# A change to a kernel

A Trainium2 kernel in Tile for eight cores. Each change is traced through the code before it is run; then its result is given, and at the end why.

## The inputs

From the reference program:

~~~python
D_MODEL = 1024
BATCH = 1
SEQ = 512
DEPTH = 1
MEM_LEN = 256
MIX_WIDTH = 768
N_BRANCHES = 3
RNN_BLOCKS = 8
RNN_BLOCK = MIX_WIDTH // RNN_BLOCKS
RNN_CONV = 4
LRU_C = 8.0
GLA_HEADS = 4
GLA_DK = MIX_WIDTH // 2 // GLA_HEADS
GLA_DV = MIX_WIDTH // GLA_HEADS
GLA_LOW_RANK = 16
GLA_NORMALIZER = 16.0
GLA_CHUNK = 64
MEM_HEADS = 4
MEM_HEAD_DIM = MIX_WIDTH // MEM_HEADS
D_FF = 3 * D_MODEL
FFN_CONV = 3
EPS = 1e-6
IN_SPLITS = (MIX_WIDTH, GLA_HEADS * GLA_DK, GLA_HEADS * GLA_DK, GLA_HEADS * GLA_DV,
             GLA_HEADS * GLA_DV, GLA_LOW_RANK, MEM_HEADS * MEM_HEAD_DIM, N_BRANCHES * D_MODEL)
N_IN = sum(IN_SPLITS)
kernel_name = "hybrid_rglru_gla_memxattn_convffn"
~~~

The reference program's inputs, by name, type and shape, before any split over the cores:

~~~text
x: bfloat16 [1, 512, 1024]
mem: bfloat16 [1, 256, 1024]
norm_mix: bfloat16 [1, 1024]
w_in: bfloat16 [1, 1024, 6928]
rnn_conv_w: bfloat16 [1, 4, 768]
rnn_conv_b: bfloat16 [1, 768]
rg_w_a: bfloat16 [1, 8, 96, 96]
rg_b_a: bfloat16 [1, 8, 96]
rg_w_x: bfloat16 [1, 8, 96, 96]
rg_b_x: bfloat16 [1, 8, 96]
rg_lambda: bfloat16 [1, 768]
gla_w_decay: bfloat16 [1, 16, 384]
gla_b_decay: bfloat16 [1, 384]
gla_norm: bfloat16 [1, 768]
mem_norm: bfloat16 [1, 1024]
w_mem_kv: bfloat16 [1, 1024, 1536]
w_branch: bfloat16 [1, 3, 768, 1024]
w_out: bfloat16 [1, 1024, 1024]
norm_ffn: bfloat16 [1, 1024]
w_up: bfloat16 [1, 1024, 6144]
ffn_conv_w: bfloat16 [1, 3, 6144]
ffn_conv_b: bfloat16 [1, 6144]
w_down: bfloat16 [1, 3072, 1024]
final_norm: bfloat16 [1024]
~~~

## The kernel

This version passes the check below.

~~~python
import concourse.bass as bass
import concourse.tile as tile
from concourse import mybir
BF = mybir.dt.bfloat16
F32 = mybir.dt.float32
A = mybir.AluOpType
ACT = mybir.ActivationFunctionType
ALL8 = ("core_a", "core_b", "hbm")
EPS = 1e-6
ET = mybir.EngineType
NLE = "natural_log_exp_and_others"
EXPO = "exp_and_others"
GELU = "gelu_apprx_tanh_and_others"
def input_shard_spec():
    return {
        "rnn_conv_w": (None, None, ALL8),
        "rnn_conv_b": (None, ALL8),
        "rg_w_a": (None, ALL8, None, None),
        "rg_b_a": (None, ALL8, None),
        "rg_w_x": (None, ALL8, None, None),
        "rg_b_x": (None, ALL8, None),
        "rg_lambda": (None, ALL8),
        "gla_w_decay": (None, None, ("core_a", "core_b")),
        "gla_b_decay": (None, ("core_a", "core_b")),
        "gla_norm": (None, ALL8),
        "w_branch": (None, None, None, ALL8),
        "w_out": (None, None, ALL8),
        "norm_ffn": (None, ALL8),
        "w_down": (None, None, ALL8),
        "final_norm": (ALL8,),
    }
def kernel(tc, ins, outs):
    nc = tc.nc
    out = outs[0]
    x = ins["x"]
    mem = ins["mem"]
    w_in = ins["w_in"]
    w_kv = ins["w_mem_kv"]
    w_up = ins["w_up"]
    sp, act, dve, pool, pe = nc.sync, nc.scalar, nc.vector, nc.gpsimd, nc.tensor
    pid_s = sp.partition_id()
    pid_g = pool.partition_id()
    half_off = (pe.partition_id() % 2) * 256
    half2 = (dve.partition_id() % 2) * 2
    with (
        tc.sbuf_pool(name="w", bufs=1) as wp,
        tc.psum_pool(name="ps", bufs=8) as pp,
    ):
        def T(shape, dt, name, tag=None, bufs=None):
            kw = {}
            if tag:
                kw["tag"] = tag
            if bufs:
                kw["bufs"] = bufs
            return wp.tile(shape, dt, name=name, **kw)
        def PS(name):
            return pp.tile([128, 512], F32, name=name, tag="mm")
        ga = T([96, 8, 512], BF, "ga")
        gb = T([96, 8, 512], BF, "gb")
        gc = T([96, 8, 2, 256], BF, "gc")
        gm = [T([128, 8, 256], BF, f"gm{s}") for s in range(2)]
        gx = [T([128, 8, 260], BF, f"gx{s}") for s in range(2)]
        gact = [[T([128, 8, 256], BF, f"gact{s}{j}") for j in range(3)] for s in range(2)]
        gy = [T([128, 8, 260], BF, f"gy{s}") for s in range(2)]
        recv = [ga, gb, gc, *gm, *gx, *gact[0], *gact[1], *gy]
        with (
            tc.collective(
                replica_groups=[list(range(8))],
                shared_outs=[t[:] for t in recv],
                sems=len(recv),
            ) as cc,
            tc.manual_schedule(engines={ET.PE, ET.Activation, ET.DVE, ET.Pool, ET.SP}),
        ):
            sem_of = {id(t): s for t, s in zip(recv, cc.sems)}
            def gather(dst, src):
                s = sem_of[id(dst)]
                pat = "R p f -> S p R f" if len(dst.shape) == 3 else "R p a f -> S p R a f"
                inc = cc.remote_dma_broadcast_einops(dst[:], src, remote_sem=s, repeat=pat)
                cc.wait_inc(s, inc, acquire=[dst[:]])
            act.preload_act_table_set(NLE)
            ident = T([128, 128], BF, "ident")
            pool.memset(ident[:], 0.0)
            pool.affine_select(out=ident[:], in_=ident[:], compare_op=A.not_equal, fill=1.0, base=0,
                               pattern=[[-1, 128]], channel_multiplier=1)
            ones = T([128, 128], BF, "ones")
            dve.memset(ones[:], 1.0)
            cst = T([128, 4], F32, "cst")
            dve.memset(cst[:, 0:1], EPS)
            dve.memset(cst[:, 1:2], 1.0)
            dve.memset(cst[:, 2:3], 1e-30)
            dve.memset(cst[:, 3:4], -1.3862943611198906)
            c_eps, c_one, c_tiny, c_lnq = (cst[:, i:i + 1] for i in range(4))
            mhalf = T([128, 2], F32, "mhalf")
            dve.memset(mhalf[:], -0.5)
            rmask = T([96, 8, 64], F32, "rmask", tag="tR")
            dve.memset(rmask[:], 1.0)
            dve.memset(rmask[:, :, 0:1], 0.0)
            zz = T([112, 3 + 512], BF, "zz")
            dve.memset(zz[0:96, 0:3], 0.0)
            def pload(shape, dt, name, src, sub=None):
                t = T(shape, dt, name)
                pool.dma_start(out=t[:] if sub is None else sub(t), in_=src)
                return t
            nmix_f = pload([128, 8], F32, "nmix_f", ins["norm_mix"][0].rearrange("(k p) -> p k", p=128))
            wdec = pload([112, 96], BF, "wdec", ins["gla_w_decay"][0], lambda t: t[96:112, :])
            bdec_f = pload([96, 1], F32, "bdec_f", ins["gla_b_decay"][0].unsqueeze(1))
            rcw_f = pload([96, 4], F32, "rcw_f", ins["rnn_conv_w"][0].rearrange("k c -> c k"))
            rcb_f = pload([96, 1], F32, "rcb_f", ins["rnn_conv_b"][0].unsqueeze(1))
            rlam_f = pload([96, 1], F32, "rlam_f", ins["rg_lambda"][0].unsqueeze(1))
            rga = pload([96, 96], BF, "rga", ins["rg_w_a"][0, 0])
            rgx = pload([96, 96], BF, "rgx", ins["rg_w_x"][0, 0])
            rba_f = pload([96, 1], F32, "rba_f", ins["rg_b_a"][0, 0].unsqueeze(1))
            rbx_f = pload([96, 1], F32, "rbx_f", ins["rg_b_x"][0, 0].unsqueeze(1))
            nmem_f = pload([128, 8], F32, "nmem_f", ins["mem_norm"][0].rearrange("(k p) -> p k", p=128))
            gln_f = pload([96, 1], F32, "gln_f", ins["gla_norm"][0].unsqueeze(1))
            nffn_f = pload([128, 1], F32, "nffn_f", ins["norm_ffn"][0].unsqueeze(1))
            fcw_f = T([128, 2, 3, 3], F32, "fcw_f")
            fcb_f = T([128, 2, 3], F32, "fcb_f")
            xt = T([128, 4, 1024], BF, "xt", tag="tA")
            for j in range(4):
                sp.dma_start(out=xt[:, j, :], in_=x[0, j * 128:(j + 1) * 128, :])
            memt = T([128, 2, 1024], BF, "memt", tag="tG")
            def kcols(src, c0, n):
                return src[0, :, bass.ds(c0, n)].rearrange("(k p) n -> p k n", p=128)
            def wcols(name, src, c0, n):
                t = T([128, 8, n], BF, name)
                sp.dma_start(out=t[:], in_=kcols(src, c0, n))
                return t
            head = pid_s // 2
            other = pid_s + 1 - 2 * (pid_s % 2)
            wrd = T([128, 8, 112], BF, "wrd")
            sp.dma_start(out=wrd[:, :, 0:96], in_=kcols(w_in, pid_s * 96, 96))
            sp.dma_start(out=wrd[:, :, 96:112], in_=w_in[0, :, 3072:3088].rearrange("(k p) n -> p k n", p=128))
            wk = wcols("wk", w_in, head * 96 + 1152, 96)
            wq = wcols("wq", w_in, head * 96 + 768, 96)
            wv = T([128, 8, 2, 96], BF, "wv")
            sp.dma_start(out=wv[:, :, 0, :], in_=kcols(w_in, pid_s * 96 + 1536, 96))
            sp.dma_start(out=wv[:, :, 1, :], in_=kcols(w_in, other * 96 + 1536, 96))
            for j in range(2):
                sp.dma_start(out=memt[:, j, :], in_=mem[0, j * 128:(j + 1) * 128, :])
            wg = wcols("wg", w_in, pid_s * 96 + 2304, 96)
            wkv = T([128, 8, 2, 192], BF, "wkv", tag="tW")
            for e in range(2):
                sp.dma_start(out=wkv[:, :, e, :], in_=kcols(w_kv, head * 192 + 768 * e, 192))
            wmq = wcols("wmq", w_in, head * 192 + 3088, 192)
            wgt = [wcols(f"wgt{n}", w_in, pid_s * 128 + (3856 + 1024 * n), 128) for n in range(3)]
            wb = T([96, 3, 8, 128], BF, "wb")
            for n in (0, 1, 2):
                sp.dma_start(out=wb[:, n], in_=ins["w_branch"][0, n].rearrange("(r p) d -> p r d", p=96))
            xc = T([128, 4, 128], BF, "xc")
            sp.dma_start(out=xc[:], in_=x[0, :, bass.ds(pid_s * 128, 128)].rearrange("(j p) d -> p j d", p=128))
            wo = T([128, 8, 128], BF, "wo")
            sp.dma_start(out=wo[:], in_=ins["w_out"][0].rearrange("(k p) d -> p k d", p=128))
            wu = T([128, 8, 2, 384], BF, "wu")
            for gv in range(2):
                sp.dma_start(out=wu[:, :, gv, :], in_=kcols(w_up, pid_s * 384 + 3072 * gv, 384))
            wd = T([128, 8, 3, 128], BF, "wd", tag="tW")
            sp.dma_start(out=wd[:], in_=ins["w_down"][0].rearrange("(r p j) d -> p r j d", p=128, j=3))
            junk_a = T([128, 1024], BF, "junk_a")
            junk_v = T([128, 1024], BF, "junk_v", tag="tJ")
            def stat(eng, src, j, ssq):
                if eng is act:
                    act.activation(junk_a[:], src[:, j, :], ACT.Square, accum_out=ssq[:, j:j + 1])
                else:
                    dve.scalar_tensor_tensor(junk_v[:], src[:, j, :], 1.0, src[:, j, :], A.mult, A.mult,
                                             accum_out=ssq[:, j:j + 1])
            def rstd_small(rst, ssq):
                act.activation(rst, ssq, ACT.Ln, bias=c_eps, scale=1.0 / 1024)
                act.activation(rst, rst, ACT.Exp, scale=-0.5)
            def scaled(eng, dst, src, sc):
                if eng is act:
                    act.mul(dst, src, sc)
                else:
                    dve.tensor_scalar(dst, src, sc, None, A.mult)
            hT = T([128, 8, 512], BF, "hT", tag="tB")
            ssqx = T([128, 4], F32, "ssqx")
            rstx = T([128, 4], F32, "rstx")
            ones_f = T([128, 128], F32, "ones_f")
            dve.memset(ones_f[:], 1.0)
            banks = [PS(f"trx{k}") for k in range(8)]
            stat(act, xt, 0, ssqx)
            stat(dve, xt, 1, ssqx)
            for hx in range(2):
                for j in (2 * hx, 2 * hx + 1):
                    for k in range(8):
                        pe.matmul(banks[k][:, j * 128:(j + 1) * 128], xt[:, j, k * 128:(k + 1) * 128], ident[:],
                                  start=True, stop=True)
                cs = slice(hx * 256, (hx + 1) * 256)
                for k in range(8):
                    scaled(act if k % 2 == 0 else dve, hT[:, k, cs], banks[k][:, cs], nmix_f[:, k:k + 1])
            stat(act, xt, 2, ssqx)
            stat(dve, xt, 3, ssqx)
            rstd_small(rstx[:], ssqx[:])
            dgx = T([128, 4, 128], F32, "dgx", tag="dg")
            for j in range(4):
                scaled(dve if j % 2 == 0 else act, dgx[:, j, :], ident[:], rstx[:, j:j + 1])
            def mm8(ps, m, w, k0=0, k1=8):
                for k in range(k0, k1):
                    pe.matmul(ps[0:m, :], w(k), hT[:, k, :], start=(k == 0), stop=(k == 7))
            def proj_T(w, m, name):
                ps = PS(name)
                mm8(ps, m, w)
                return ps
            ps_rd = proj_T(lambda k: wrd[:, k, :], 112, "ps_rd")
            ps_bc = PS("ps_bc")
            for j in range(4):
                pe.matmul(ps_bc[:, j * 128:(j + 1) * 128], ones_f[:], dgx[:, j, :], start=True, stop=True)
            rbc = T([128, 512], F32, "rbc")
            act.copy(rbc[:], ps_bc[:])
            dve.tensor_tensor(zz[:, 3:515], ps_rd[0:112, :], rbc[0:112, :], A.mult)
            rdiag = T([96, 4, 96], BF, "rdiag")
            for k in range(4):
                pool.tensor_scalar(rdiag[:, k, :], ident[0:96, 0:96], rcw_f[:, k:k + 1], None, A.mult)
            hb = T([96, 2], F32, "hb")
            pool.tensor_scalar(hb[:, 0:1], rba_f[:], 0.5, None, A.mult)
            pool.tensor_scalar(hb[:, 1:2], rbx_f[:], 0.5, None, A.mult)
            gn4 = T([96, 1], F32, "gn4")
            pool.tensor_scalar(gn4[:], gln_f[:], 0.25, None, A.mult)
            mask = T([128, 128], BF, "mask")
            pool.memset(mask[:], 1.0)
            pool.affine_select(out=mask[:], in_=mask[:], compare_op=A.is_ge, fill=0.0, base=0,
                               pattern=[[1, 128]], channel_multiplier=-1)
            pool.memset(mask[0:64, 64:128], 0.0)
            for gv in range(2):
                pool.dma_start(out=fcw_f[:, gv], in_=ins["ffn_conv_w"][0, :, bass.ds(pid_g * 384 + 3072 * gv, 384)].rearrange("k (p j) -> p k j", j=3))
                pool.dma_start(out=fcb_f[:, gv, :], in_=ins["ffn_conv_b"][0, bass.ds(pid_g * 384 + 3072 * gv, 384)].rearrange("(p j) -> p j", j=3))
            fnb = pload([128, 128], F32, "fnb", ins["final_norm"][:].partition_broadcast(128))
            ps_k = PS("ps_k")
            mm8(ps_k, 96, lambda k: wk[:, k, :], 0, 4)
            ps_dec = PS("ps_dec")
            pe.matmul(ps_dec[0:96, :], wdec[96:112, :], zz[96:112, 3:515], start=True, stop=True)
            ps_xr = PS("ps_xr")
            for k in range(4):
                pe.matmul(ps_xr[0:96, :], rdiag[:, k, :], zz[0:96, k:k + 512], start=(k == 0), stop=(k == 3))
            mm8(ps_k, 96, lambda k: wk[:, k, :], 4, 8)
            ab = T([96, 512], F32, "ab", tag="tC")
            lsm = T([96, 512], F32, "lsm", tag="tD")
            gcum = T([96, 512], F32, "gcum", tag="tE")
            kb = T([96, 512], F32, "kb", tag="kq", bufs=2)
            qb = T([96, 512], F32, "qb", tag="kq", bufs=2)
            lam = T([96, 2], F32, "lam")
            act.activation(lam[:, 0:1], rlam_f[:], ACT.Abs)
            act.activation(lam[:, 0:1], lam[:, 0:1], ACT.Exp, scale=-1.0)
            act.activation(lam[:, 0:1], lam[:, 0:1], ACT.Ln, bias=c_one[0:96])
            act.activation(ab[:], ps_dec[0:96, :], ACT.Abs, bias=bdec_f[:])
            act.activation(ab[:], ab[:], ACT.Exp, scale=-1.0)
            act.activation(ab[:], ab[:], ACT.Ln, bias=c_one[0:96])
            dve.tensor_scalar(lsm[:], ps_dec[0:96, :], bdec_f[:], 0.0, A.add, A.min)
            xr = T([96, 512], BF, "xr")
            dve.tensor_scalar(xr[:], ps_xr[0:96, :], rcb_f[:], None, A.add)
            dve.tensor_scalar(lam[:, 1:2], rlam_f[:], 0.0, 4.0, A.min, A.mult)
            dve.scalar_tensor_tensor(lam[:, 1:2], lam[:, 0:1], -4.0, lam[:, 1:2], A.mult, A.add)
            dve.tensor_tensor(lsm[:], lsm[:], ab[:], A.subtract)
            dve.tensor_tensor_scan(gcum[:], rmask[:].rearrange("p a b -> p (a b)"), lsm[:], 0.0, A.mult, A.add)
            dve.tensor_tensor(kb[:], ps_k[0:96, :], rbc[0:96, :], A.mult)
            ps_q = proj_T(lambda k: wq[:, k, :], 96, "ps_q")
            ps_ra, ps_rx = PS("ps_ra"), PS("ps_rx")
            pe.matmul(ps_ra[0:96, :], rga[:], xr[:], start=True, stop=True)
            pe.matmul(ps_rx[0:96, :], rgx[:], xr[:], start=True, stop=True)
            ep = T([96, 512], F32, "ep")
            en = T([96, 512], F32, "en", tag="tF")
            act.activation(en[:], gcum[:], ACT.Exp, scale=-1.0 / 16)
            act.activation(ep[:], gcum[:], ACT.Exp, scale=1.0 / 16)
            ke = T([96, 512], BF, "ke")
            qe = T([96, 512], BF, "qe")
            dve.tensor_tensor(ke[:], kb[:], en[:], A.mult)
            dve.scalar_tensor_tensor(qb[:], ps_q[0:96, :], 96.0 ** -0.5, rbc[0:96, :], A.mult, A.mult)
            dve.tensor_tensor(qe[:], qb[:], ep[:], A.mult)
            vt = T([128, 4, 192], BF, "vt")
            def v_step(h2):
                ps = PS(f"ps_v{h2}")
                for jj in range(2):
                    j = 2 * h2 + jj
                    for k in range(8):
                        pe.matmul(ps[:, jj * 192:(jj + 1) * 192], hT[:, k, j * 128:(j + 1) * 128],
                                  wv[:, k].rearrange("p a b -> p (a b)"), start=(k == 0), stop=(k == 7))
                for jj in range(2):
                    j = 2 * h2 + jj
                    act.mul(vt[:, j, :], ps[:, jj * 192:(jj + 1) * 192], rstx[:, j:j + 1])
            ssqm = T([128, 2], F32, "ssqm")
            rstm = T([128, 2], F32, "rstm")
            stat(act, memt, 0, ssqm)
            v_step(0)
            stat(act, memt, 1, ssqm)
            rstd_small(rstm[:], ssqm[:])
            dgm = T([128, 2, 128], F32, "dgm", tag="dg")
            for j in range(2):
                scaled(act, dgm[:, j, :], ident[:], rstm[:, j:j + 1])
            v_step(1)
            act.preload_act_table_set(EXPO)
            thr = T([96, 512], F32, "thr")
            thi = T([96, 512], F32, "thi")
            aa = T([96, 512], F32, "aa", tag="tF")
            ta = T([96, 512], F32, "ta")
            act.activation(thr[:], ps_ra[0:96, :], ACT.Tanh, bias=hb[:, 0:1], scale=0.5)
            act.activation(thi[:], ps_rx[0:96, :], ACT.Tanh, bias=hb[:, 1:2], scale=0.5)
            mT = T([128, 8, 256], BF, "mT", tag="tM")
            for kk in range(4):
                ps = PS(f"trm{kk}")
                for e in range(2):
                    for j in range(2):
                        pe.matmul(ps[:, e * 256 + j * 128:e * 256 + (j + 1) * 128],
                                  memt[:, j, (2 * kk + e) * 128:(2 * kk + e + 1) * 128], ident[:], start=True, stop=True)
                for e in range(2):
                    k = 2 * kk + e
                    scaled(act if e == 0 else dve, mT[:, k, :], ps[:, e * 256:(e + 1) * 256], nmem_f[:, k:k + 1])
            ps_kt = PS("ps_kt")
            for j in range(4):
                pe.matmul(ps_kt[:, j * 96:(j + 1) * 96], ke[:, j * 128:(j + 1) * 128], ident[0:96, 0:96],
                          start=True, stop=True)
            ket = T([128, 4, 96], BF, "ket")
            dve.tensor_copy(ket[:].rearrange("p a b -> p (a b)"), ps_kt[:, 0:384])
            ps_sc = PS("ps_sc")
            for j in range(4):
                s = slice(j * 128, (j + 1) * 128)
                pe.matmul(ps_sc[:, s], ke[:, s], qe[:, s], start=True, stop=True)
            scT = T([128, 4, 128], BF, "scT")
            dve.tensor_tensor(scT[:], ps_sc[:].rearrange("p (a b) -> p a b", a=4),
                              mask[:].unsqueeze(1).to_broadcast([128, 4, 128]), A.mult)
            act.activation(ta[:], thr[:], ACT.Tanh, bias=lam[:, 1:2], scale=lam[:, 1:2])
            st = T([96, 7, 192], BF, "st", tag="tS1")
            tst = [None]
            def kv_step(c):
                j, r = c // 2, (c % 2) * 64
                pk = PS(f"ps_kv{c}")
                pe.matmul(pk[0:96, 0:192], ket[r:r + 64, j, :], vt[r:r + 64, j, :], start=True, stop=True)
                tn = T([96, 192], F32, f"tst{c}", tag="tst", bufs=3)
                if c == 0:
                    dve.tensor_copy(tn[:], pk[0:96, 0:192])
                else:
                    dve.scalar_tensor_tensor(tn[:], tst[0][:], ep[:, c * 64 - 1:c * 64], pk[0:96, 0:192], A.mult, A.add)
                act.mul(st[:, c, :], tn[:], ep[:, c * 64 + 63:c * 64 + 64])
                tst[0] = tn
            ps_g = PS("ps_g")
            for k in range(8):
                mm8(ps_g, 96, lambda k: wg[:, k, :], k, k + 1)
                if k < 7:
                    kv_step(k)
            act.activation(aa[:], thr[:], ACT.Exp, bias=lam[:, 1:2], scale=lam[:, 1:2])
            zg = T([96, 512], F32, "zg", tag="kq", bufs=2)
            thg = T([96, 512], F32, "thg", tag="tE")
            dve.tensor_tensor(zg[:], ps_g[0:96, :], rbc[0:96, :], A.mult)
            act.activation(thg[:], zg[:], ACT.Tanh, scale=0.5)
            ps_bm = PS("ps_bm")
            for j in range(2):
                pe.matmul(ps_bm[0:96, j * 128:(j + 1) * 128], ones_f[:, 0:96], dgm[:, j, :], start=True, stop=True)
            ps_mk = PS("ps_mk")
            for e in range(2):
                for k in range(8):
                    pe.matmul(ps_mk[0:96, e * 256:(e + 1) * 256], wkv[:, k, 0, e * 96:(e + 1) * 96], mT[:, k, :],
                              start=(k == 0), stop=(k == 7))
            rbm = T([96, 256], F32, "rbm")
            act.copy(rbm[:], ps_bm[0:96, 0:256])
            mkT = T([96, 2, 256], BF, "mkT")
            dve.tensor_tensor(mkT[:], ps_mk[0:96, :].rearrange("p (a b) -> p a b", a=2),
                              rbm[:].unsqueeze(1).to_broadcast([96, 2, 256]), A.mult)
            po = [PS("ps_o0"), PS("ps_o1")]
            for hf in range(2):
                for j in range(4):
                    s = slice(j * 128, (j + 1) * 128)
                    pe.matmul(po[hf][0:96, s], vt[:, j, hf * 96:(hf + 1) * 96], scT[:, j, :], start=(j == 0), stop=False)
                    for c in (2 * j, 2 * j + 1):
                        if c == 0:
                            continue
                        sc = slice(c * 64, (c + 1) * 64)
                        pe.matmul(po[hf][0:96, sc], st[:, c - 1, hf * 96:(hf + 1) * 96], qe[:, sc],
                                  start=False, stop=(c == 7))
            sq = T([96, 2, 512], BF, "sq", tag="tS0")
            for hf in range(2):
                act.activation(sq[:, hf, :], po[hf][0:96, :], ACT.Square)
            act.preload_act_table_set(NLE)
            mqT = T([96, 2, 256], BF, "mqT")
            ps_mq = PS("ps_mq")
            for e in range(2):
                for k in range(8):
                    pe.matmul(ps_mq[0:96, e * 256:(e + 1) * 256], wmq[:, k, e * 96:(e + 1) * 96],
                              hT[:, k, bass.ds(half_off, 256)], start=(k == 0), stop=(k == 7))
            act.copy(mqT[:].rearrange("p a b -> p (a b)"), ps_mq[0:96, :])
            rown = T([128, 4], F32, "rown")
            SC = 192.0 ** -0.5
            dve.tensor_scalar(rown[:, 0:2], rstx[:, bass.ds(half2, 2)], SC, None, A.mult)
            dve.tensor_scalar(rown[:, 2:4], rown[:, 0:2], -1.0, None, A.mult)
            dve.scalar_tensor_tensor(thg[:], thg[:], 1.0, zg[:], A.add, A.mult)
            dve.scalar_tensor_tensor(thg[:], po[0][0:96, :], gn4[:], thg[:], A.mult, A.mult)
            ps_ss = PS("ps_ss")
            for hf in range(2):
                pe.matmul(ps_ss[0:96, :], ones[0:96, 0:96], sq[:, hf, :], start=(hf == 0), stop=(hf == 1))
            ps_s = PS("ps_s")
            for t in range(2):
                for e in range(2):
                    pe.matmul(ps_s[:, t * 256:(t + 1) * 256], mqT[:, e, t * 128:(t + 1) * 128], mkT[:, e, :],
                              start=(e == 0), stop=(e == 1))
            mx = T([128, 2], F32, "mx")
            sm = T([128, 2], F32, "sm")
            dve.reduce_max(mx[:], ps_s[:].rearrange("p (a b) -> p a b", a=2), axis=mybir.AxisListType.X)
            dve.tensor_tensor(mx[:], mx[:], rown[:, 2:4], A.mult)
            l2 = T([96, 512], F32, "l2", tag="tC")
            ro = T([96, 512], F32, "ro", tag="tD")
            act.activation(ro[:], ps_ss[0:96, :], ACT.Ln, bias=c_eps[0:96], scale=1.0 / 192)
            act.activation(ro[:], ro[:], ACT.Exp, scale=-0.5)
            pr = T([128, 2, 256], F32, "pr", tag="tJ")
            prb = T([128, 2, 256], BF, "prb")
            for t in range(2):
                act.activation(pr[:, t, :], ps_s[:, t * 256:(t + 1) * 256], ACT.Exp, bias=mx[:, t:t + 1],
                               scale=rown[:, t:t + 1], accum_out=sm[:, t:t + 1])
            dve.reciprocal(sm[:], sm[:])
            for t in range(2):
                dve.tensor_scalar(prb[:, t, :], pr[:, t, :], sm[:, t:t + 1], 0.5, A.mult, A.mult)
            ob = T([96, 512], BF, "ob")
            dve.tensor_tensor(ob[:], thg[:], ro[:], A.mult)
            gather(gb, ob[:])
            act.activation(l2[:], ta[:], ACT.Ln, bias=c_one[0:96], scale=-1.0)
            act.activation(ta[:], ta[:], ACT.Ln, bias=c_tiny[0:96], scale=-2.0)
            dve.scalar_tensor_tensor(thi[:], thi[:], 1.0, xr[:], A.add, A.mult)
            dve.tensor_tensor(ta[:], ta[:], l2[:], A.subtract)
            act.activation(ta[:], ta[:], ACT.Exp, bias=c_lnq[0:96], scale=0.5)
            act.preload_act_table_set(GELU)
            dve.tensor_tensor(thi[:], thi[:], ta[:], A.mult)
            oa = T([96, 512], BF, "oa")
            dve.tensor_tensor_scan(oa[:], aa[:], thi[:], 0.0, A.mult, A.add)
            gather(ga, oa[:])
            mv = T([128, 2, 192], BF, "mv")
            ps_mv = PS("ps_mv")
            for e in range(2):
                for k in range(8):
                    pe.matmul(ps_mv[:, e * 192:(e + 1) * 192], mT[:, k, e * 128:(e + 1) * 128], wkv[:, k, 1, :],
                              start=(k == 0), stop=(k == 7))
            for e in range(2):
                act.mul(mv[:, e, :], ps_mv[:, e * 192:(e + 1) * 192], rstm[:, e:e + 1])
            thn = T([128, 3, 512], BF, "thn", tag="tG")
            def gate_step(n):
                ps = proj_T(lambda k: wgt[n][:, k, :], 128, f"ps_gt{n}")
                zt = T([128, 512], F32, f"zt{n}", tag="kq", bufs=2)
                dve.tensor_tensor(zt[:], ps[:], rbc[:], A.mult)
                act.activation(thn[:, n, :], zt[:], ACT.Tanh, scale=0.5)
            gate_step(0)
            ps_pt = PS("ps_pt")
            for m_ in range(2):
                for t in range(2):
                    pe.matmul(ps_pt[:, m_ * 256 + t * 128:m_ * 256 + (t + 1) * 128], prb[:, t, m_ * 128:(m_ + 1) * 128],
                              ident[:], start=True, stop=True)
            pT = T([128, 2, 256], BF, "pT")
            act.copy(pT[:].rearrange("p a b -> p (a b)"), ps_pt[:])
            gate_step(1)
            ps_oc = PS("ps_oc")
            for e in range(2):
                for m_ in range(2):
                    pe.matmul(ps_oc[0:96, e * 256:(e + 1) * 256], mv[:, m_, e * 96:(e + 1) * 96], pT[:, m_, :],
                              start=(m_ == 0), stop=(m_ == 1))
            oc = T([96, 2, 256], BF, "oc")
            act.copy(oc[:].rearrange("p a b -> p (a b)"), ps_oc[0:96, :])
            gather(gc, oc[:])
            gate_step(2)
            fdiag = T([128, 2, 3, 3, 128], BF, "fdiag", tag="tM")
            for gv in range(2):
                for j in range(3):
                    for k in range(3):
                        dve.tensor_scalar(fdiag[:, gv, j, k, :], ident[:], fcw_f[:, gv, k, j:j + 1], None, A.mult)
            mg = [T([128, 256], BF, f"mg{s}") for s in range(2)]
            def proj_step(s):
                tl = slice(s * 256, (s + 1) * 256)
                tm = T([128, 3, 256], BF, f"tm{s}", tag=f"tS{s}")
                for n, g in ((0, ga), (1, gb), (2, gc)):
                    ps = PS(f"ps_p{s}{n}")
                    for r in range(8):
                        rhs = gc[:, 2 * (r // 2) + s, r % 2, :] if n == 2 else g[:, r, tl]
                        pe.matmul(ps[:, 0:256], wb[:, n, r, :], rhs, start=(r == 0), stop=(r == 7))
                    dve.scalar_tensor_tensor(tm[:, n, :], thn[:, n, tl], 1.0, ps[:, 0:256], A.add, A.mult)
                    if n == 1:
                        dve.tensor_tensor(tm[:, 0, :], tm[:, 0, :], tm[:, 1, :], A.add)
                dve.tensor_tensor(mg[s][:], tm[:, 0, :], tm[:, 2, :], A.add)
                gather(gm[s], mg[s][:])
            def put_hilo(dst, v):
                dve.tensor_copy(dst[:, 256:258], v)
                dve.tensor_tensor(dst[:, 258:260], v, dst[:, 256:258], A.subtract)
            x2b = [T([128, 256], BF, f"x2b{s}") for s in range(2)]
            def wout_step(s):
                ps = PS(f"ps_wo{s}")
                for t in range(2):
                    pe.matmul(ps[:, t * 128:(t + 1) * 128], xc[:, 2 * s + t, :], ident[:], start=(t == 0), stop=False)
                for k in range(8):
                    pe.matmul(ps[:, 0:256], wo[:, k, :], gm[s][:, k, :], start=False, stop=(k == 7))
                xs = T([128, 260], BF, f"xs{s}")
                sqx = T([128, 256], BF, f"sqx{s}")
                act.activation(sqx[:], ps[:, 0:256], ACT.Square)
                dve.tensor_scalar(xs[:, 0:256], ps[:, 0:256], nffn_f[:], None, A.mult)
                act.copy(x2b[s][:], ps[:, 0:256])
                pst = PS(f"ps_st{s}")
                for t in range(2):
                    pe.matmul(pst[:, t:t + 1], sqx[:, t * 128:(t + 1) * 128], ones[:, 0:1], start=True, stop=True)
                put_hilo(xs, pst[:, 0:2])
                gather(gx[s], xs[:])
            def rstd_of(g, name):
                tot = T([128, 2], F32, name)
                dve.reduce_sum(tot[:], g[:, :, 256:260].rearrange("p r (h t) -> p t r h", h=2),
                               axis=mybir.AxisListType.XY)
                dve.tensor_scalar(tot[:], tot[:], 1.0 / 1024, EPS, A.mult, A.add)
                pool.tensor_tensor(tot[:], tot[:], mhalf[:], A.pow)
                return tot
            rbf = T([128, 2, 256], F32, "rbf", tag="tR")
            def rbf_step(s):
                rs = rstd_of(gx[s], f"rs2{s}")
                psb = PS(f"ps_bc{s}")
                for t in range(2):
                    dg = T([128, 128], BF, f"dgf{s}{t}", tag="dgf", bufs=2)
                    dve.tensor_scalar(dg[:], ident[:], rs[:, t:t + 1], None, A.mult)
                    pe.matmul(psb[:, t * 128:(t + 1) * 128], ones[:], dg[:], start=True, stop=True)
                act.copy(rbf[:, s, :], psb[:, 0:256])
            ub = T([128, 2, 3, 2 + 512], BF, "ub", tag="tA")
            dve.memset(ub[:, :, :, 0:2], 0.0)
            def up_mm(s, j):
                r = []
                for gv in range(2):
                    ps = PS(f"ps_u{s}{j}{gv}")
                    for k in range(8):
                        pe.matmul(ps[:, 0:256], wu[:, k, gv, j::3], gx[s][:, k, 0:256], start=(k == 0), stop=(k == 7))
                    r.append(ps)
                return r
            def up_ev(s, j, pss):
                for gv in range(2):
                    dve.tensor_tensor(ub[:, gv, j, 2 + 256 * s:258 + 256 * s], pss[gv][:, 0:256], rbf[:, s, :], A.mult)
            def up_conv(s, j):
                pc = []
                for gv in range(2):
                    pcv = PS(f"ps_c{s}{j}{gv}")
                    for k in range(3):
                        pe.matmul(pcv[:, 0:256], fdiag[:, gv, j, k, :], ub[:, gv, j, 256 * s + k:256 * s + k + 256],
                                  start=(k == 0), stop=(k == 2))
                    pc.append(pcv)
                gl = T([128, 256], BF, f"gl{s}{j}", tag="gl", bufs=3)
                act.activation(gl[:], pc[0][:, 0:256], ACT.Gelu_apprx_tanh, bias=fcb_f[:, 0, j:j + 1])
                av = T([128, 256], BF, f"av{s}{j}", tag="av", bufs=3)
                dve.scalar_tensor_tensor(av[:], pc[1][:, 0:256], fcb_f[:, 1, j:j + 1], gl[:], A.add, A.mult)
                gather(gact[s][j], av[:])
            def down_step(s):
                psd = PS(f"ps_d{s}")
                ys = T([128, 260], BF, f"ys{s}")
                yq = T([128, 2], F32, f"yq{s}")
                for t in range(2):
                    tl = slice(t * 128, (t + 1) * 128)
                    pe.matmul(psd[:, tl], x2b[s][:, tl], ident[:], start=(t == 0), stop=False)
                for j in range(3):
                    for t in range(2):
                        tl = slice(t * 128, (t + 1) * 128)
                        for r in range(8):
                            pe.matmul(psd[:, tl], gact[s][j][:, r, tl], wd[:, r, j, :], start=False,
                                      stop=(j == 2 and t == 1 and r == 7))
                for t in range(2):
                    tl = slice(t * 128, (t + 1) * 128)
                    act.activation(junk_a[:, 0:128], psd[:, tl], ACT.Square, accum_out=yq[:, t:t + 1])
                    dve.tensor_tensor(ys[:, tl], psd[:, tl], fnb[:], A.mult)
                put_hilo(ys, yq[:])
                gather(gy[s], ys[:])
            ot4 = T([128, 4, 8, 128], BF, "ot4", tag="tB")
            def out_step(s):
                rs = rstd_of(gy[s], f"rsf{s}")
                for t in range(2):
                    ot = ot4[:, 2 * s + t]
                    r0 = s * 256 + t * 128
                    if t == 0:
                        dve.tensor_scalar(ot, gy[s][:, :, 0:128], rs[:, 0:1], None, A.mult)
                    else:
                        act.mul(ot, gy[s][:, :, 128:256], rs[:, 1:2])
                    (sp if t == 0 else act).dma_start(out=out[0, r0:r0 + 128, :], in_=ot.rearrange("p r d -> p (r d)"))
            proj_step(0)
            proj_step(1)
            wout_step(0)
            wout_step(1)
            pend = None
            for s in range(2):
                for j in range(3):
                    pss = up_mm(s, j)
                    if j == 0:
                        rbf_step(s)
                    up_ev(s, j, pss)
                    if pend is not None:
                        up_conv(*pend)
                    pend = (s, j)
            up_conv(*pend)
            down_step(0)
            down_step(1)
            out_step(0)
            out_step(1)
~~~

## The check

Each version is built for the chip and then run in the instruction-level simulator with its race detector on. The run must end, and the outputs must be finite and agree with the reference within bounds. A version can fail by a data race, a semaphore race, a deadlock, NaN or inf, wrong values, a read of memory that it has not written, or a refusal by the build. The simulator fills memory that was never written with NaN and refuses most reads of bytes that still belong to an earlier tile. Tile gives a tile its slot at its first write; tiles of one tag take their slots in the order in which the code first writes them, while other ready work may be reordered; a deadlock over slots is found when the kernel is built.

## Change 1, to the kernel above

~~~diff
--- before.py
+++ after.py
@@ -131,13 +131,12 @@
             wrd = T([128, 8, 112], BF, "wrd")
             sp.dma_start(out=wrd[:, :, 0:96], in_=kcols(w_in, pid_s * 96, 96))
             sp.dma_start(out=wrd[:, :, 96:112], in_=w_in[0, :, 3072:3088].rearrange("(k p) n -> p k n", p=128))
-            wk = wcols("wk", w_in, head * 96 + 1152, 96)
-            wq = wcols("wq", w_in, head * 96 + 768, 96)
-            wv = T([128, 8, 2, 96], BF, "wv")
-            sp.dma_start(out=wv[:, :, 0, :], in_=kcols(w_in, pid_s * 96 + 1536, 96))
-            sp.dma_start(out=wv[:, :, 1, :], in_=kcols(w_in, other * 96 + 1536, 96))
             for j in range(2):
                 sp.dma_start(out=memt[:, j, :], in_=mem[0, j * 128:(j + 1) * 128, :])
+            wqkv = T([128, 8, 384], BF, "wqkv", tag="tQ")
+            for i, c0 in enumerate((head * 96 + 1152, head * 96 + 768, pid_s * 96 + 1536, other * 96 + 1536)):
+                sp.dma_start(out=wqkv[:, :, i * 96:(i + 1) * 96], in_=kcols(w_in, c0, 96))
+            wk, wq, wv = wqkv[:, :, 0:96], wqkv[:, :, 96:192], wqkv[:, :, 192:384]
             wg = wcols("wg", w_in, pid_s * 96 + 2304, 96)
             wkv = T([128, 8, 2, 192], BF, "wkv", tag="tW")
             for e in range(2):
@@ -177,17 +176,24 @@
             rstx = T([128, 4], F32, "rstx")
             ones_f = T([128, 128], F32, "ones_f")
             dve.memset(ones_f[:], 1.0)
-            banks = [PS(f"trx{k}") for k in range(8)]
+            def warm(n):
+                ps = PS("warm")
+                for _ in range(n):
+                    pe.matmul(ps[:], ones[:], ones[:].unsqueeze(1).to_broadcast([128, 4, 128]), start=True, stop=True)
+            warm(6)
             stat(act, xt, 0, ssqx)
             stat(dve, xt, 1, ssqx)
             for hx in range(2):
-                for j in (2 * hx, 2 * hx + 1):
+                banks = [PS(f"trx{hx}{b}") for b in range(4)]
+                for jj in range(2):
+                    j = 2 * hx + jj
                     for k in range(8):
-                        pe.matmul(banks[k][:, j * 128:(j + 1) * 128], xt[:, j, k * 128:(k + 1) * 128], ident[:],
+                        c0 = (k % 2) * 256 + jj * 128
+                        pe.matmul(banks[k // 2][:, c0:c0 + 128], xt[:, j, k * 128:(k + 1) * 128], ident[:],
                                   start=True, stop=True)
-                cs = slice(hx * 256, (hx + 1) * 256)
                 for k in range(8):
-                    scaled(act if k % 2 == 0 else dve, hT[:, k, cs], banks[k][:, cs], nmix_f[:, k:k + 1])
+                    scaled(act if k // 2 % 2 == 0 else dve, hT[:, k, hx * 256:(hx + 1) * 256],
+                           banks[k // 2][:, (k % 2) * 256:(k % 2 + 1) * 256], nmix_f[:, k:k + 1])
             stat(act, xt, 2, ssqx)
             stat(dve, xt, 3, ssqx)
             rstd_small(rstx[:], ssqx[:])
@@ -208,6 +214,9 @@
             rbc = T([128, 512], F32, "rbc")
             act.copy(rbc[:], ps_bc[:])
             dve.tensor_tensor(zz[:, 3:515], ps_rd[0:112, :], rbc[0:112, :], A.mult)
+            ssqm = T([128, 2], F32, "ssqm")
+            rstm = T([128, 2], F32, "rstm")
+            stat(dve, memt, 0, ssqm)
             rdiag = T([96, 4, 96], BF, "rdiag")
             for k in range(4):
                 pool.tensor_scalar(rdiag[:, k, :], ident[0:96, 0:96], rcw_f[:, k:k + 1], None, A.mult)
@@ -245,6 +254,12 @@
             act.activation(ab[:], ps_dec[0:96, :], ACT.Abs, bias=bdec_f[:])
             act.activation(ab[:], ab[:], ACT.Exp, scale=-1.0)
             act.activation(ab[:], ab[:], ACT.Ln, bias=c_one[0:96])
+            rstd_small(rstm[:], ssqm[:])
+            act.preload_act_table_set(EXPO)
+            dgm = T([128, 2, 128], F32, "dgm", tag="dg")
+            for j in range(2):
+                pool.tensor_scalar(dgm[:, j, :], ident[:], rstm[:, j:j + 1], None, A.mult)
+            stat(dve, memt, 1, ssqm)
             dve.tensor_scalar(lsm[:], ps_dec[0:96, :], bdec_f[:], 0.0, A.add, A.min)
             xr = T([96, 512], BF, "xr")
             dve.tensor_scalar(xr[:], ps_xr[0:96, :], rcb_f[:], None, A.add)
@@ -273,27 +288,25 @@
                     j = 2 * h2 + jj
                     for k in range(8):
                         pe.matmul(ps[:, jj * 192:(jj + 1) * 192], hT[:, k, j * 128:(j + 1) * 128],
-                                  wv[:, k].rearrange("p a b -> p (a b)"), start=(k == 0), stop=(k == 7))
+                                  wv[:, k, :], start=(k == 0), stop=(k == 7))
                 for jj in range(2):
                     j = 2 * h2 + jj
                     act.mul(vt[:, j, :], ps[:, jj * 192:(jj + 1) * 192], rstx[:, j:j + 1])
-            ssqm = T([128, 2], F32, "ssqm")
-            rstm = T([128, 2], F32, "rstm")
-            stat(act, memt, 0, ssqm)
-            v_step(0)
-            stat(act, memt, 1, ssqm)
-            rstd_small(rstm[:], ssqm[:])
-            dgm = T([128, 2, 128], F32, "dgm", tag="dg")
-            for j in range(2):
-                scaled(act, dgm[:, j, :], ident[:], rstm[:, j:j + 1])
-            v_step(1)
-            act.preload_act_table_set(EXPO)
             thr = T([96, 512], F32, "thr")
             thi = T([96, 512], F32, "thi")
             aa = T([96, 512], F32, "aa", tag="tF")
             ta = T([96, 512], F32, "ta")
             act.activation(thr[:], ps_ra[0:96, :], ACT.Tanh, bias=hb[:, 0:1], scale=0.5)
             act.activation(thi[:], ps_rx[0:96, :], ACT.Tanh, bias=hb[:, 1:2], scale=0.5)
+            pool.tensor_scalar(thi[:], thi[:], 1.0, None, A.add)
+            pool.tensor_tensor(thi[:], thi[:], xr[:], A.mult)
+            v_step(0)
+            v_step(1)
+            fdiag = T([128, 2, 3, 3, 128], BF, "fdiag", tag="tQ")
+            for gv in range(2):
+                for j in range(3):
+                    for k in range(3):
+                        pool.tensor_scalar(fdiag[:, gv, j, k, :], ident[:], fcw_f[:, gv, k, j:j + 1], None, A.mult)
             mT = T([128, 8, 256], BF, "mT", tag="tM")
             for kk in range(4):
                 ps = PS(f"trm{kk}")
@@ -303,7 +316,7 @@
                                   memt[:, j, (2 * kk + e) * 128:(2 * kk + e + 1) * 128], ident[:], start=True, stop=True)
                 for e in range(2):
                     k = 2 * kk + e
-                    scaled(act if e == 0 else dve, mT[:, k, :], ps[:, e * 256:(e + 1) * 256], nmem_f[:, k:k + 1])
+                    scaled(act if kk % 2 == 0 else dve, mT[:, k, :], ps[:, e * 256:(e + 1) * 256], nmem_f[:, k:k + 1])
             ps_kt = PS("ps_kt")
             for j in range(4):
                 pe.matmul(ps_kt[:, j * 96:(j + 1) * 96], ke[:, j * 128:(j + 1) * 128], ident[0:96, 0:96],
@@ -341,6 +354,11 @@
             thg = T([96, 512], F32, "thg", tag="tE")
             dve.tensor_tensor(zg[:], ps_g[0:96, :], rbc[0:96, :], A.mult)
             act.activation(thg[:], zg[:], ACT.Tanh, scale=0.5)
+            l2 = T([96, 512], F32, "l2", tag="tC")
+            act.preload_act_table_set(NLE)
+            act.activation(l2[:], ta[:], ACT.Ln, bias=c_one[0:96], scale=-1.0)
+            act.activation(ta[:], ta[:], ACT.Ln, bias=c_tiny[0:96], scale=-2.0)
+            dve.tensor_tensor(ta[:], ta[:], l2[:], A.subtract)
             ps_bm = PS("ps_bm")
             for j in range(2):
                 pe.matmul(ps_bm[0:96, j * 128:(j + 1) * 128], ones_f[:, 0:96], dgm[:, j, :], start=True, stop=True)
@@ -354,6 +372,11 @@
             mkT = T([96, 2, 256], BF, "mkT")
             dve.tensor_tensor(mkT[:], ps_mk[0:96, :].rearrange("p (a b) -> p a b", a=2),
                               rbm[:].unsqueeze(1).to_broadcast([96, 2, 256]), A.mult)
+            act.activation(ta[:], ta[:], ACT.Exp, bias=c_lnq[0:96], scale=0.5)
+            dve.tensor_tensor(thi[:], thi[:], ta[:], A.mult)
+            oa = T([96, 512], BF, "oa")
+            dve.tensor_tensor_scan(oa[:], aa[:], thi[:], 0.0, A.mult, A.add)
+            gather(ga, oa[:])
             po = [PS("ps_o0"), PS("ps_o1")]
             for hf in range(2):
                 for j in range(4):
@@ -368,7 +391,6 @@
             sq = T([96, 2, 512], BF, "sq", tag="tS0")
             for hf in range(2):
                 act.activation(sq[:, hf, :], po[hf][0:96, :], ACT.Square)
-            act.preload_act_table_set(NLE)
             mqT = T([96, 2, 256], BF, "mqT")
             ps_mq = PS("ps_mq")
             for e in range(2):
@@ -394,7 +416,6 @@
             sm = T([128, 2], F32, "sm")
             dve.reduce_max(mx[:], ps_s[:].rearrange("p (a b) -> p a b", a=2), axis=mybir.AxisListType.X)
             dve.tensor_tensor(mx[:], mx[:], rown[:, 2:4], A.mult)
-            l2 = T([96, 512], F32, "l2", tag="tC")
             ro = T([96, 512], F32, "ro", tag="tD")
             act.activation(ro[:], ps_ss[0:96, :], ACT.Ln, bias=c_eps[0:96], scale=1.0 / 192)
             act.activation(ro[:], ro[:], ACT.Exp, scale=-0.5)
@@ -409,16 +430,7 @@
             ob = T([96, 512], BF, "ob")
             dve.tensor_tensor(ob[:], thg[:], ro[:], A.mult)
             gather(gb, ob[:])
-            act.activation(l2[:], ta[:], ACT.Ln, bias=c_one[0:96], scale=-1.0)
-            act.activation(ta[:], ta[:], ACT.Ln, bias=c_tiny[0:96], scale=-2.0)
-            dve.scalar_tensor_tensor(thi[:], thi[:], 1.0, xr[:], A.add, A.mult)
-            dve.tensor_tensor(ta[:], ta[:], l2[:], A.subtract)
-            act.activation(ta[:], ta[:], ACT.Exp, bias=c_lnq[0:96], scale=0.5)
             act.preload_act_table_set(GELU)
-            dve.tensor_tensor(thi[:], thi[:], ta[:], A.mult)
-            oa = T([96, 512], BF, "oa")
-            dve.tensor_tensor_scan(oa[:], aa[:], thi[:], 0.0, A.mult, A.add)
-            gather(ga, oa[:])
             mv = T([128, 2, 192], BF, "mv")
             ps_mv = PS("ps_mv")
             for e in range(2):
@@ -451,11 +463,6 @@
             act.copy(oc[:].rearrange("p a b -> p (a b)"), ps_oc[0:96, :])
             gather(gc, oc[:])
             gate_step(2)
-            fdiag = T([128, 2, 3, 3, 128], BF, "fdiag", tag="tM")
-            for gv in range(2):
-                for j in range(3):
-                    for k in range(3):
-                        dve.tensor_scalar(fdiag[:, gv, j, k, :], ident[:], fcw_f[:, gv, k, j:j + 1], None, A.mult)
             mg = [T([128, 256], BF, f"mg{s}") for s in range(2)]
             def proj_step(s):
                 tl = slice(s * 256, (s + 1) * 256)
~~~

### Trace

1. The hunks in order.
 - `wk`, `wq`, `wv` become slices of one tile `wqkv` [128, 8, 384], tag `tQ`; the `memt` loads move ahead of it.
 - A `warm(6)` PSUM tile is added. The `trx` transposes use 4 banks per half, with columns `(k % 2) * 256 + jj * 128`.
 - `ssqm`, `rstm` and `stat(dve, memt, 0, ssqm)` move to just after `zz`.
 - After the `ab` Ln: `rstd_small(rstm)`, an EXPO preload, `dgm` on Pool (tag `dg`), then `stat(dve, memt, 1, ssqm)`.
 - `v_step` reads `wv[:, k, :]`; the old statistics block goes; `thi` gets +1 and times `xr` on Pool; both `v_step` calls follow; `fdiag` moves to Pool, tag `tQ`.
 - The `mT` eviction engine is picked by `kk`.
 - `l2`, the two `ta` Lns and the subtract move up under an NLE preload; the last `ta` Exp, the scan and `gather(ga)` move before `po`.
 - The old copies of these, the NLE preload after `sq`, and the old `fdiag` are removed.

2. `wqkv`. Four DMAs with i = 0..3 fill columns 0:96, 96:192, 192:288 and 288:384. Their sources are the k, q, own v and other v columns. `wv = wqkv[:, :, 192:384]` keeps own v before other v, as `p a b -> p (a b)` did. Bytes per partition are 8*384*2 = 6144, against 1536 + 1536 + 3072 = 6144 before. Every column is written before `ps_k`, `ps_q` and `v_step` read it.

3. Tag `tQ`. Does `fdiag` (2*3*3*128*2 = 4608 bytes) take the slot while `wqkv` is live? The last reader in the code is `v_step(1)`, and the first `fdiag` write is the Pool loop after it. Pool waits for the release, which depends on PE. PE in `v_step` needs `hT` and PSUM slots; the slots are freed by ACT and DVE evictions. The Pool instructions just ahead are the `dgm` and `thi` ones, which like the earlier ones precede the loop in Pool's own order, so no edge leads back to it. The `fcw_f` operand is loaded by the earlier Pool-issued DMAs. No cycle is found.

4. `warm` and the transposes. `ones[:].unsqueeze(1).to_broadcast([128, 4, 128])` gives 512 moving columns, one bank of fp32, which fits the limit the Trainium skill gives on its PSUM page. `ones` is written by `dve.memset`. For hx = 0, jj = 0: k = 0 writes bank 0 columns 0:128, and k = 1 writes bank 0 columns 256:384. With jj = 1 the columns are 128:256 and 384:512. At k = 7 the bank is 3. Evictions read `banks[k // 2]` at `(k % 2) * 256`, so k = 7 reads bank 3 columns 256:512, in the order token = jj*128. Each output has one `start=True` matmul and nothing accumulates, so clearing the bank's written bits does not disturb the finished data. Banks 0 and 2 go to ACT, 1 and 3 to DVE, so one engine reads each bank.

5. `dgm` and the memory statistics. The writers of `ssqm` are `stat(dve, memt, 0, ssqm)`, with `accum_out=ssq[:, 0:1]`, and `stat(dve, memt, 1, ssqm)`, with `accum_out=ssq[:, 1:2]`. Does the second one precede the use? The order in the code is:
 - `stat(dve, memt, 0, ssqm)` after `zz`;
 - `rstd_small(rstm[:], ssqm[:])` after the `ab` Ln;
 - the preload, and `dgm[:, j, :]` for j = 0 and 1 from `rstm[:, j:j + 1]`;
 - `stat(dve, memt, 1, ssqm)`.
 `rstd_small` runs `act.activation(rst, ssq, ACT.Ln, ...)` over the whole [128, 2] tile. At that point column 0 has been written and column 1 has not.

6. Could something else have filled column 1, or could dependency tracking put the write first? `ssqm = T([128, 2], F32, "ssqm")` has no tag and no memset, so its slot belongs to this name alone. The removed `stat(act, memt, 1, ssqm)` was the only other writer. Tile draws edges from code order: the later DVE write of column 1 is a write after the ACT read, so it is held behind the Ln. Every schedule therefore reads column 1 unwritten. No line recomputes `rstm` afterwards.

7. Consequence if the run went on. The unwritten bytes are NaN, so `rstm[:, 1]` is NaN. It enters `dgm[:, 1, :]`, then `ps_bm` columns 128:256, `rbm`, `mkT`, the softmax and `mv[:, 1, :]` by `act.mul(..., rstm[:, e:e + 1])`. The root access is the Ln of step 5.

8. The remaining moves, briefly.
 - `dgm` reuses the `dg` slot of `dgx`, whose last reader is the `ps_bc` matmul, earlier in the code. Its Pool operands `ident`, `rstm` and `dgm` are all in SBUF, as Pool requires.
 - `thi` is written by ACT Tanh, then by two SBUF-only Pool ops, with `xr` written earlier by DVE; DVE reads it later in `thi * ta`. The value (1 + tanh) * xr is unchanged.
 - `l2` takes tag `tC` after `ab`; the last read of `ab` is the `lsm` subtract, earlier in the code.
 - `ta` holds the Tanh of `thr`, written before the Lns. `aa` is written before the scan.
 - `ps_g`, `po` and `mT` keep their readers and writers. In the `mT` split each bank has one evicting engine.
 - Table sets: `thr`, `thi`, `ta` and `thg` run under EXPO, whose set holds tanh; the Lns run after the NLE preload.

9. Could a stall come before the Ln? ACT waits there for DVE's column 0 statistic, which needs `memt` (loaded ahead of `wqkv`) and `junk_v`. DVE waits only later, at the column 1 write, for ACT's Ln. ACT's `ab` chain needs `ps_dec`, fed by `zz`, which DVE wrote before. The waits run one way, so the Ln is reached.

10. Weighing. Slots, banks and operands all closed. The one fault is certain on every schedule: the ACT Ln reads `ssqm[:, 1:2]` before its only write. The NaN that would follow is a result of that read, so the forecast is a failure by a read of memory never written.

Verdict before the run: it reads memory that it has not written, or goes out of bounds (chance of passing: 3 in 100).

### Result

The version read memory that it had not written, or went out of bounds.

~~~text
concourse.bass_interp.WorkerFailure: Worker process crashed during simulation: 1 (exit code 1), 2 (exit code 1), 3 (exit code 1), 4 (exit code 1), 5 (exit code 1), 6 (exit code 1), 7 (exit code 1), 8 (exit code 1)
Worker 1 raised RuntimeError: Attempt to read data for sbuf tensor ssqm_316 (id: 65) accessed memory that's partially uninitialized
(The other workers' errors are in this exception's `raised`, and on stderr.)
~~~

## Why change 1 failed

Another version passed the same check. Against the failing version:

~~~diff
--- before.py
+++ after.py
@@ -213,10 +213,11 @@
                 pe.matmul(ps_bc[:, j * 128:(j + 1) * 128], ones_f[:], dgx[:, j, :], start=True, stop=True)
             rbc = T([128, 512], F32, "rbc")
             act.copy(rbc[:], ps_bc[:])
-            dve.tensor_tensor(zz[:, 3:515], ps_rd[0:112, :], rbc[0:112, :], A.mult)
             ssqm = T([128, 2], F32, "ssqm")
             rstm = T([128, 2], F32, "rstm")
             stat(dve, memt, 0, ssqm)
+            dve.tensor_tensor(zz[:, 3:515], ps_rd[0:112, :], rbc[0:112, :], A.mult)
+            stat(dve, memt, 1, ssqm)
             rdiag = T([96, 4, 96], BF, "rdiag")
             for k in range(4):
                 pool.tensor_scalar(rdiag[:, k, :], ident[0:96, 0:96], rcw_f[:, k:k + 1], None, A.mult)
@@ -259,7 +260,6 @@
             dgm = T([128, 2, 128], F32, "dgm", tag="dg")
             for j in range(2):
                 pool.tensor_scalar(dgm[:, j, :], ident[:], rstm[:, j:j + 1], None, A.mult)
-            stat(dve, memt, 1, ssqm)
             dve.tensor_scalar(lsm[:], ps_dec[0:96, :], bdec_f[:], 0.0, A.add, A.min)
             xr = T([96, 512], BF, "xr")
             dve.tensor_scalar(xr[:], ps_xr[0:96, :], rcb_f[:], None, A.add)
~~~

The message names `ssqm` as partly uninitialized. In the failing version `stat(dve, memt, 0, ssqm)` writes `ssqm[:, 0:1]`. Then `rstd_small(rstm[:], ssqm[:])` has ACT run Ln over both columns. The only writer of `ssqm[:, 1:2]`, `stat(dve, memt, 1, ssqm)`, stands after that, behind the two `dgm` lines. Tile takes dependencies from the order in which the code issues accesses. So the Ln waits for nothing on column 1, and the later DVE write is ordered behind the read. `ssqm` has no tag and no memset. The message does not name the reader, but the Ln is the only instruction in the printed kernel that reads `ssqm`.

The rule comes from the code together with the stated check: every byte of a tile that an instruction such as this Ln reads must have an earlier write in the program.

In the repair, the line added in the first hunk, `stat(dve, memt, 1, ssqm)`, placed ahead of `rstd_small`, removes the read of unwritten bytes, and the second hunk drops the late copy. This is a cure, since the Ln then gets the real sum of squares. Moving `stat(dve, memt, 0, ssqm)` ahead of the `zz` line does not bear on the fault.

A chip would be harmed too: the Ln would take whatever SBUF held, and `rstm[:, 1:2]` feeds `dgm` and `mv` (not run).

The trace in hindsight. The forecast was right. Step 5 decided it, by setting the full-tile Ln against the second `stat`; step 6 ruled out any other writer and any reordering. Step 4's phrase "in the order token = jj*128" holds for the half it traces, hx = 0. For both halves the token offset is hx*256 + jj*128, since the destination is `hT[:, k, hx * 256:(hx + 1) * 256]`; the layout is right. The sums 6144 and 4608 hold. The result settles that a read of `ssqm` is reached while part of it is unwritten; that the part is column 1 follows from the code. The pass of the repaired version, whose diff leaves them alone, fits the closings on `tQ`, `dg`, the banks and the Pool operands, for that simulator only.

To carry over. When a change moves the per-column writers of a small statistics tile and its whole-tile reader to separate places, check that every column's writer stands before that reader in the code.
